# A change to a kernel

A Trainium2 kernel in Tile for eight cores. Each change is traced through the code before it is run; then its result is given, and at the end why.

## The inputs

From the reference program:

~~~python
D_MODEL = 1024
BATCH = 1
SEQ = 256
DEPTH = 2
CHUNK = 64
Q_BLOCK = 128
HEAD_DIM = 64
FOX_HEADS = 8
SB_HEADS = 8
FOX_WIDTH = FOX_HEADS * HEAD_DIM
SB_WIDTH = SB_HEADS * HEAD_DIM
BRANCH_WIDTH = FOX_WIDTH
N_BRANCHES = 2
IN_WIDTH = 3 * FOX_WIDTH + FOX_HEADS + 3 * SB_WIDTH + N_BRANCHES * D_MODEL
PEER_HEADS = 8
PEER_DK = 128
N_KEYS = 128
N_EXPERTS = N_KEYS * N_KEYS
PEER_TOPK = 16
PEER_BLOCK = 128
EPS = 1e-6
kernel_name = "hybrid_fox_stickbreak_peer_adaln"
_drawn_inputs = setup_float32
def setup_float32(seed: int = 0) -> dict:
    key = jax.random.key(0)
    ks = jax.random.split(key, 18)
    D = D_MODEL
    def nrm(k, shape, s):
        return jax.random.normal(k, shape, jnp.float32) * s
    return {
        "x": nrm(ks[0], (BATCH, SEQ, D), 1.0),
        "c": nrm(ks[1], (BATCH, D), 1.0),
        "ada_w": nrm(ks[2], (DEPTH, D, 6 * D), 0.5 * D ** -0.5),
        "ada_b": nrm(ks[3], (DEPTH, 6 * D), 0.02),
        "attn_norm": 1.0 + nrm(ks[4], (DEPTH, D), 0.02),
        "ffn_norm": 1.0 + nrm(ks[5], (DEPTH, D), 0.02),
        "w_in": nrm(ks[6], (DEPTH, D, IN_WIDTH), D ** -0.5),
        "fox_bf": jnp.linspace(1.0, 5.0, FOX_HEADS, dtype=jnp.float32)[None, :]
                  + nrm(ks[7], (DEPTH, FOX_HEADS), 0.1),
        "fox_q_gain": 1.0 + nrm(ks[8], (DEPTH, HEAD_DIM), 0.02),
        "fox_k_gain": 1.0 + nrm(ks[9], (DEPTH, HEAD_DIM), 0.02),
        "w_branch": nrm(ks[10], (DEPTH, N_BRANCHES, BRANCH_WIDTH, D), BRANCH_WIDTH ** -0.5),
        "w_out": nrm(ks[11], (DEPTH, D, D), D ** -0.5),
        "peer_wq": nrm(ks[12], (DEPTH, D, PEER_HEADS * PEER_DK), D ** -0.5),
        "peer_k1": nrm(ks[13], (DEPTH, PEER_HEADS, N_KEYS, PEER_DK // 2), (PEER_DK // 2) ** -0.5),
        "peer_k2": nrm(ks[14], (DEPTH, PEER_HEADS, N_KEYS, PEER_DK // 2), (PEER_DK // 2) ** -0.5),
        "peer_u": nrm(ks[15], (DEPTH, N_EXPERTS, D), D ** -0.5),
        "peer_v": nrm(ks[16], (DEPTH, N_EXPERTS, D), 1.0),
    }
def setup_float32(seed=0):
    import zlib
    import numpy as np
    out = dict(_drawn_inputs(seed))
    spreads = {}
    factors = {'attn_norm': 3.087, 'fox_q_gain': 5.63, 'fox_k_gain': 5.832}
    for name, (base, spread) in spreads.items():
        noise = np.random.default_rng([zlib.crc32(name.encode()), seed]).standard_normal(out[name].shape)
        drawn = base * np.exp(spread * noise) if base else spread * noise
        out[name] = __import__('jax').numpy.asarray(drawn.astype(out[name].dtype))
    for name, factor in factors.items():
        out[name] = (out[name] * factor).astype(out[name].dtype)
    return out
def setup_inputs():
    return {k: jnp.asarray(v).astype(jnp.bfloat16) for k, v in setup_float32(0).items()}
~~~

## The kernel

This version passes the check below. Lines that stand in the diff are not repeated here, as marked.

~~~python
import numpy as np
import concourse.bass as bass
import concourse.tile as tile
from concourse import mybir
ACT = mybir.ActivationFunctionType
ALU = mybir.AluOpType
AX = mybir.AxisListType
F32 = mybir.dt.float32
BF16 = mybir.dt.bfloat16
F16 = mybir.dt.float16
U32 = mybir.dt.uint32
I32 = mybir.dt.int32
# ... lines 13 to 21 stand in the diff
        "peer_v": (None, eight, None),
    }
def _constants():
    p = np.arange(128)
    ident = np.eye(128)
    foxmask = np.concatenate([np.zeros((128, 128)), np.where(p[None, :] > p[:, None], NEG, 0.0)], 1)
    tri = (p[:, None] <= p[None, :]).astype(np.float64)
    lneg = -(p[:, None] >= p[None, :]).astype(np.float64)
    strict = (p[:, None] < p[None, :]).astype(np.float64)
# ... lines 31 to 42 stand in the diff
        o += c.shape[1]
    return np.concatenate(cols, 1).astype(np.float32), offs
def kernel(tc, ins, outs):
    nc = tc.nc
    out = outs[0]
    pid = nc.partition_id()
    V, S, G, T = nc.vector, nc.scalar, nc.gpsimd, nc.tensor
    from contextlib import ExitStack
    with ExitStack() as es:
        cp = es.enter_context(tc.sbuf_pool(name="const", bufs=1))
        wp = es.enter_context(tc.sbuf_pool(name="w", bufs=1))
        st = es.enter_context(tc.sbuf_pool(name="st", bufs=2))
        wk = es.enter_context(tc.sbuf_pool(name="wk", bufs=1))
        sm = es.enter_context(tc.sbuf_pool(name="sm", bufs=2))
        ps = es.enter_context(tc.psum_pool(name="ps", bufs=1))
        def pst(shape, dt, tag, bufs):
            return ps.tile(shape, dt, name=tag, tag=tag, bufs=bufs)
        xown = wk.tile([128, 2, 128], BF16, name="xown", tag="xown")
        nc.sync.dma_start(out=xown[:], in_=ins["x"][0, :, bass.ds(pid * 128, 128)].rearrange("(a p) d -> p a d", p=128))
        cnp, offs = _constants()
        ctab = nc.inline_tensor(cnp)
        cf = cp.tile([128, cnp.shape[1]], F32, name="cf")
        nc.scalar.dma_start(out=cf[:], in_=ctab[:, :])
        def csl(i):
# ... lines 67 to 80 stand in the diff
        V.memset(negones_f[:], -1.0)
        invd = cp.tile([128, 8], F32, name="invd")
        V.memset(invd[:], 1.0 / 1024)
        inv64 = cp.tile([64, 64], F32, name="inv64")
# ... lines 85 to 111 stand in the diff
                nc.sync.dma_start(out=win[:, :, dst0:dst0 + n], in_=src[:, :, bass.ds(pid * n + off, n)])
            for g in range(2):
# ... lines 114 to 132 stand in the diff
        def load_u(l):
            uT = wp.tile([128, 8, 2048], BF16, name="uT", tag="uT")
            for c8 in range(8):
                un = st.tile([128, 2, 1024], BF16, name="un", tag="un", bufs=3)
                nc.sync.dma_start(out=un[:], in_=ins["peer_u"][l, c8 * 256:(c8 + 1) * 256, :].rearrange("(i p) d -> p i d", p=128))
                for dk in range(0, 8, 4):
                    pt = pst([128, 4, 256], BF16, "tr", 2)
                    for d4 in range(4):
                        for i in range(2):
                            T.transpose(pt[:, d4, i * 128:(i + 1) * 128],
                                        un[:, i, (dk + d4) * 128:(dk + d4 + 1) * 128], ident)
                    dst = uT[:, dk:dk + 4, c8 * 256:(c8 + 1) * 256]
                    if dk == 0:
                        V.tensor_copy(dst, pt[:])
                    else:
                        S.copy(dst, pt[:])
            return uT
        def load_v(l):
            v = wp.tile([128, 16, 1024], BF16, name="vw", tag="vw")
            for q in range(2):
                nc.sync.dma_start(out=v[:, q * 8:(q + 1) * 8, :],
                                  in_=ins["peer_v"][l, q * 1024:(q + 1) * 1024, :].rearrange("(i p) d -> p i d", p=128))
            return v
        def allgather(dst, src):
            with tc.collective(replica_groups=GROUPS, shared_outs=[dst], sems=1) as cc:
                inc = cc.remote_dma_broadcast_einops(dst, src, remote_sem=cc.sems[0], repeat="R p f -> S p R f")
                cc.wait_inc(cc.sems[0], 16, acquire=[dst])
        def alltoall(dst, src):
# ... lines 161 to 196 stand in the diff
        xres = wk.tile([128, 256], F32, name="xres", tag="xres", bufs=2)
        V.tensor_copy(xres[:], pt[:].rearrange("p a t -> p (a t)"))
        def split(l, name, tag, src):
            if l == 0:
                t = wk.tile([128, 2, 256], BF16, name=name, tag=tag)
                S.copy(t[:, 0, :], src)
                V.tensor_tensor(t[:, 1, :], src, t[:, 0, :], op=ALU.subtract)
            else:
                t = wk.tile([128, 1, 256], F16, name=name, tag=tag)
                V.tensor_copy(t[:, 0, :], src)
            return t
        def gather(l, name, src):
            P = 2 if l == 0 else 1
            t = wk.tile([128, 8, P, 256], BF16 if l == 0 else F16, name=name, tag="gat", bufs=2)
            allgather(t[:].rearrange("p r a f -> p r (a f)"), src[:].rearrange("p a f -> p (a f)"))
            return t
        def norm_mod(l, w2, xres):
            sq = wk.tile([128, 256], F32, name="sq", tag="r")
            V.tensor_tensor(sq[:], xres[:], xres[:], op=ALU.mult)
            pm = pst([128, 512], F32, "mm", 4)
            T.matmul(pm[0:1, 0:256], lhsT=invd[:, 0:1], rhs=sq[:], start=True, stop=True)
            part = wk.tile([1, 256], F32, name="part", tag="part")
            V.tensor_copy(part[:], pm[0:1, 0:256])
            parts = wk.tile([8, 256], F32, name="parts", tag="parts")
            with tc.collective(replica_groups=GROUPS, shared_outs=[parts[:]], sems=1) as cc:
                cc.remote_dma_broadcast_einops(parts[:], part[:], remote_sem=cc.sems[0], repeat="R p f -> S (R p) f")
                cc.wait_inc(cc.sems[0], 16, acquire=[parts[:]])
# ... lines 224 to 239 stand in the diff
            KP = [(k, a) for k in range(8) for a in range(P)]
            pqk = pst([128, 2, 256], F32, "mm", 4)
            for j in range(2):
                for k, a in KP:
                    T.matmul(pqk[:, j, :], lhsT=win[:, k, j * 128:(j + 1) * 128], rhs=h[:, k, a, :],
                             start=(k + a == 0), stop=(k == 7 and a == P - 1))
            pv = pst([128, 2, 256], F32, "mm", 4)
            for a in range(2):
                for k, b in KP:
                    T.matmul(pv[:, a, 0:129], lhsT=h[:, k, b, a * 128:(a + 1) * 128], rhs=win[:, k, 256:385],
                             start=(k + b == 0), stop=(k == 7 and b == P - 1))
            qk = wk.tile([128, 2, 256], F32, name="qk", tag="qk")
            S.mul(qk[64:128, 0, :], pqk[64:128, 0, :], 0.125)
            V.tensor_copy(qk[64:128, 1, :], pqk[64:128, 1, :])
            sq2 = wk.tile([64, 2, 256], F32, name="sq2", tag="sq2")
            S.square(sq2[:], pqk[0:64, :, :])
            pn = pst([128, 512], F32, "mm", 4)
            T.matmul(pn[0:64, :], lhsT=inv64[:], rhs=sq2[:].rearrange("p a t -> p (a t)"), start=True, stop=True)
            rq = wk.tile([64, 2, 256], F32, name="rq", tag="sq2")
            S.activation(rq[:].rearrange("p a t -> p (a t)"), pn[0:64, :], ACT.Ln, bias=epsc[0:64, 0:1])
            S.activation(rq[:], rq[:], ACT.Exp, scale=-0.5)
            gq = sm.tile([64, 2], F32, name="gq", tag="gq")
            V.tensor_scalar_mul(gq[:, 0:1], cols[0:64, 52 + l:53 + l], 0.125)
            V.tensor_copy(gq[:, 1:2], cols[0:64, 54 + l:55 + l])
            for j in range(2):
                V.scalar_tensor_tensor(qk[0:64, j, :], in0=pqk[0:64, j, :], scalar=gq[:, j:j + 1], in1=rq[:, j, :],
                                       op0=ALU.mult, op1=ALU.mult)
            vb = wk.tile([128, 2, 128], AD, name="vb", tag="vb")
            S.copy(vb[:], pv[:, :, 0:128])
            fu = sm.tile([128, 2], F32, name="fu", tag="fu")
            V.tensor_scalar(fu[:], pv[:, :, 128], bft[:, l:l + 1], -1.0, op0=ALU.add, op1=ALU.mult)
            fe = sm.tile([128, 2], F32, name="fe", tag="fe")
            V.tensor_scalar_min(fe[:], fu[:], 40.0)
            S.activation(fe[:], fe[:], ACT.Exp)
            S.activation(fe[:], fe[:], ACT.Ln, bias=1.0)
            nf = sm.tile([128, 2], F32, name="nf", tag="nf")
            V.tensor_tensor(nf[:], fu[:], fe[:], op=ALU.max)
# ... lines 277 to 283 stand in the diff
            V.tensor_scalar_min(az[:], pz[:, 0:384], 40.0)
            S.activation(az[:], az[:], ACT.Exp)
            S.activation(az[:], az[:], ACT.Ln, bias=1.0)
            sp = wk.tile([128, 384], F32, name="sp", tag="sp")
            V.tensor_tensor(sp[:], pz[:, 0:384], az[:], op=ALU.max)
            V.tensor_tensor(sp[:], sp[:], c_m01, op=ALU.mult)
            T.matmul(pz[:, 0:256], lhsT=c_lneg, rhs=sp[:, 0:256], start=False, stop=True, skip_group_check=True)
            T.matmul(pz[:, 128:256], lhsT=negones_f[:], rhs=sp[:, 256:384], start=False, stop=True, skip_group_check=True)
            T.matmul(pz[:, 256:384], lhsT=c_lneg, rhs=sp[:, 256:384], start=False, stop=True, skip_group_check=True)
# ... lines 293 to 299 stand in the diff
            T.matmul(pS0[:, 0:128], lhsT=ident, rhs=foxmask[:, 128:256], start=False, stop=True)
            T.matmul(pS[:, 128:384], lhsT=qk[0:64, 0, 128:256], rhs=qk[0:64, 1, :], start=True, stop=False)
            T.matmul(pS[:, 128:256], lhsT=nfb[:, 0, :], rhs=c_tri, start=False, stop=False, skip_group_check=True)
            T.matmul(pS[:, 256:384], lhsT=nfb[:, 0, :], rhs=ones_f[:], start=False, stop=False, skip_group_check=True)
            T.matmul(pS[:, 256:384], lhsT=nfb[:, 1, :], rhs=c_tri, start=False, stop=False, skip_group_check=True)
            T.matmul(pS[:, 128:384], lhsT=ident, rhs=foxmask, start=False, stop=True)
            pf = wk.tile([128, 384], AD, name="pf", tag="pf")
            nm = sm.tile([128, 2], F32, name="nm", tag="nm")
            ss = sm.tile([128, 2], F32, name="ss", tag="ss")
            for a, (lo, hi) in enumerate([(0, 128), (128, 384)]):
                pSa = pS if a else pS0
                V.tensor_reduce(nm[:, a:a + 1], pSa[:, lo:hi], axis=AX.X, op=ALU.max, negate=True)
                S.activation(pf[:, lo:hi], pSa[:, lo:hi], ACT.Exp, bias=nm[:, a:a + 1], accum_out=ss[:, a:a + 1])
            V.reciprocal(ss[:], ss[:])
            for a, (lo, hi) in enumerate([(0, 128), (128, 384)]):
                V.tensor_scalar_mul(pf[:, lo:hi], pf[:, lo:hi], ss[:, a:a + 1])
            ptf = pst([128, 3, 128], AD, "tr", 2)
            idt = csl(0) if l == 0 else ident16[:]
            T.transpose(ptf[:, 0, :], pf[:, 0:128], idt)
            T.transpose(ptf[:, 1, :], pf[:, 128:256], idt)
            T.transpose(ptf[:, 2, :], pf[:, 256:384], idt)
            pTf = wk.tile([128, 384], AD, name="pTf", tag="pTf")
            V.tensor_copy(pTf[:], ptf[:].rearrange("p a t -> p (a t)"))
            pyt = pst([128, 512], F32, "mm", 4)
            pyt2 = pst([128, 512], F32, "mm", 4)
            yT = wk.tile([128, 256], F32, name="yT", tag="yT")
            for g, (pp, pt) in enumerate([(pTf, pyt), (pTs, pyt2)]):
                sl = slice(64 * g, 64 * g + 64)
                T.matmul(pt[sl, 0:256], lhsT=vb[:, 0, sl], rhs=pp[:, 0:256], start=True, stop=True)
                T.matmul(pt[sl, 128:256], lhsT=vb[:, 1, sl], rhs=pp[:, 256:384], start=False, stop=True, skip_group_check=True)
                if g == 0:
                    V.tensor_copy(yT[sl, :], pt[sl, 0:256])
                else:
                    S.copy(yT[sl, :], pt[sl, 0:256])
            pg = pst([128, 2, 256], F32, "mm", 4)
            for g in range(2):
                for k, a in KP:
# ... lines 337 to 346 stand in the diff
            pbs = [pb0, pb1]
            for g in range(2):
                sl = slice(64 * g, 64 * g + 64)
                for hh, a in KP:
                    T.matmul(pbs[g][:, 0:256], lhsT=wb[sl, hh, :], rhs=yall[sl, hh, a, :],
                             start=(hh + a == 0), stop=(hh == 7 and a == P - 1))
            mg = gate
            V.tensor_tensor(mg[:, 0, :], pbs[0][:, 0:256], gate[:, 0, :], op=ALU.mult)
            V.tensor_tensor(mg[:, 1, :], pbs[1][:, 0:256], gate[:, 1, :], op=ALU.mult)
            V.tensor_tensor(mg[:, 0, :], mg[:, 0, :], mg[:, 1, :], op=ALU.add)
            mall = gather(l, "mall", split(l, "mp", "hp", mg[:, 0, :]))
            po = pst([128, 512], F32, "mm", 4)
            for k, a in KP:
                T.matmul(po[:, 0:256], lhsT=wo[:, k, :], rhs=mall[:, k, a, :], start=(k + a == 0), stop=(k == 7 and a == P - 1))
            xres2 = wk.tile([128, 256], F32, name="xres", tag="xres", bufs=2)
# ... lines 362 to 503 stand in the diff
        for a in range(2):
            T.transpose(pt[:, a, :], xb[:, a * 128:(a + 1) * 128], ident)
        xo = wk.tile([128, 256], BF16, name="xo", tag="xo")
        V.tensor_copy(xo[:], pt[:].rearrange("p a d -> p (a d)"))
        oall = wk.tile([128, 8, 256], BF16, name="oall", tag="gat", bufs=2)
        allgather(oall[:], xo[:])
        ov = oall[:].rearrange("p r (a d) -> p a r d", a=2)
        for a in range(2):
            nc.sync.dma_start(out=out[0, a * 128:(a + 1) * 128, :].rearrange("p (r d) -> p r d", r=8), in_=ov[:, a, :, :])
~~~

## The check

Each version is built for the chip and then run in the instruction-level simulator with its race detector on. The run must end, and the outputs must be finite and agree with the reference within bounds. A version can fail by a data race, a semaphore race, a deadlock, NaN or inf, wrong values, a read of memory that it has not written, or a refusal by the build. The simulator fills memory that was never written with NaN and refuses most reads of bytes that still belong to an earlier tile. Tile gives a tile its slot at its first write; tiles of one tag take their slots in the order in which the code first writes them, while other ready work may be reordered; a deadlock over slots is found when the kernel is built.

## Change 1, to the kernel above

~~~diff
--- before.py
+++ after.py
@@ -13,9 +13,14 @@
 GROUPS = [list(range(8))]
 EPS = 1e-6
 NEG = -1.0e30
+LOW = 400
 def input_shard_spec():
     eight = ("core_a", "core_b", "hbm")
     return {
+        "ada_w": (None, eight, None),
+        "peer_wq": (None, None, eight),
+        "peer_k1": (None, eight, None, None),
+        "peer_k2": (None, eight, None, None),
         "w_branch": (None, None, None, eight),
         "w_out": (None, None, eight),
         "peer_u": (None, eight, None),
@@ -31,12 +36,7 @@
     m01 = np.concatenate([strict, np.ones((128, 128)), strict], 1)
     mneg = np.where(m01 > 0, 0.0, NEG)
     iota16 = np.tile(np.arange(16), (128, 1))
-    h4 = p // 32
-    mask8 = np.zeros((128, 2, 8))
-    for hg in range(2):
-        mask8[p, hg, hg * 4 + h4] = 1.0
-    dsel = (p[:, None] % 32 == np.arange(32)[None, :]).astype(np.float64)
-    cols = [ident, foxmask, tri, lneg, m01, mneg, iota16, mask8.reshape(128, 16), dsel]
+    cols = [ident, foxmask, tri, lneg, m01, mneg, iota16]
     offs, o = [], 0
     for c in cols:
         offs.append((o, c.shape[1]))
@@ -67,14 +67,14 @@
             return cf[:, offs[i][0]:offs[i][0] + offs[i][1]]
         c_tri, c_lneg, c_m01, c_mneg = csl(2), csl(3), csl(4), csl(5)
         cbm = {}
-        for i in (0, 1, 6, 7, 8):
+        for i in (0, 1, 6):
             cbm[i] = cp.tile([128, offs[i][1]], BF16, name=f"cb{i}")
             V.tensor_copy(cbm[i][:], csl(i))
         def cbl(i):
             return cbm[i][:]
         ident16 = cp.tile([128, 128], F16, name="ident16")
         V.tensor_copy(ident16[:], csl(0))
-        ident, foxmask, iota16, mask8, dsel = cbl(0), cbl(1), cbl(6), cbl(7), cbl(8)
+        ident, foxmask, iota16 = cbl(0), cbl(1), cbl(6)
         ones_f = cp.tile([128, 128], F32, name="ones_f")
         V.memset(ones_f[:], 1.0)
         negones_f = cp.tile([128, 128], F32, name="negones_f")
@@ -85,27 +85,34 @@
         V.memset(inv64[:], 1.0 / 64)
         epsc = cp.tile([128, 1], F32, name="epsc")
         V.memset(epsc[:], EPS)
-        iotaE = cp.tile([128, 128, 8], BF16, name="iotaE")
-        G.iota(iotaE[:], pattern=[[1, 128], [0, 8]], base=0, channel_multiplier=0,
+        epsl = cp.tile([128, 1], F32, name="epsl")
+        V.memset(epsl[:], EPS)
+        def log_exp_table(after):
+            S.add_instruction(mybir.InstLoadActFuncSet(name=nc.get_next_instruction_name(), act_func_set_id=6,
+                                                       ins=[S.lower_ap(after)], outs=[S.lower_ap(epsl[:])]))
+        log_exp_table(epsl[:])
+        iotaE = cp.tile([128, 128, 16], BF16, name="iotaE")
+        G.iota(iotaE[:], pattern=[[1, 128], [0, 16]], base=0, channel_multiplier=0,
                allow_small_or_imprecise_dtypes=True)
         rows = cp.tile([64, 128], BF16, name="rows")
         V.memset(rows[:], 0.0)
-        nc.sync.dma_start(out=rows[0:12, :], in_=ins["ada_b"][:, :].rearrange("l (m q) -> (l m) q", q=1024)[:, bass.ds(pid * 128, 128)])
-        nc.sync.dma_start(out=rows[12:14, :], in_=ins["attn_norm"][:, bass.ds(pid * 128, 128)])
-        nc.sync.dma_start(out=rows[14:16, :], in_=ins["ffn_norm"][:, bass.ds(pid * 128, 128)])
-        nc.sync.dma_start(out=rows[44:52, :], in_=ins["c"][:, :].flatten().rearrange("(r p) -> r p", p=128))
-        nc.sync.dma_start(out=rows[52:54, 0:64], in_=ins["fox_q_gain"][:, :])
-        nc.sync.dma_start(out=rows[54:56, 0:64], in_=ins["fox_k_gain"][:, :])
+        rq_ = nc.scalar
+        rq_.dma_start(out=rows[44:45, :], in_=ins["c"][:, bass.ds(pid * 128, 128)])
+        rq_.dma_start(out=rows[0:12, :], in_=ins["ada_b"][:, :].rearrange("l (m q) -> (l m) q", q=1024)[:, bass.ds(pid * 128, 128)])
+        rq_.dma_start(out=rows[12:14, :], in_=ins["attn_norm"][:, bass.ds(pid * 128, 128)])
+        rq_.dma_start(out=rows[14:16, :], in_=ins["ffn_norm"][:, bass.ds(pid * 128, 128)])
+        rq_.dma_start(out=rows[52:54, 0:64], in_=ins["fox_q_gain"][:, :])
+        rq_.dma_start(out=rows[54:56, 0:64], in_=ins["fox_k_gain"][:, :])
         prow = pst([128, 64], BF16, "tr", 2)
         T.transpose(prow[:], rows[:], ident[0:64, 0:64])
         cols = cp.tile([128, 64], F32, name="cols")
         V.tensor_copy(cols[:], prow[:])
-        cin = cols[:, 44:52]
+        cin = cols[:, 44:45]
         bft = cp.tile([128, 2], BF16, name="bft")
         nc.sync.dma_start(out=bft[:], in_=ins["fox_bf"][:, bass.ds(pid, 1)].rearrange("l o -> (l o)").partition_broadcast(128))
         def load_w(l):
             w = {}
-            win = wp.tile([128, 8, 642], BF16, name="win", tag="win")
+            win = wp.tile([128, 8, 642], BF16, name="win", tag="win", bufs=2)
             src = ins["w_in"][l, :, :].rearrange("(k p) n -> p k n", p=128)
             for dst0, off, n in [(0, 0, 64), (64, 1544, 64), (128, 512, 64), (192, 2056, 64),
                                  (256, 1024, 64), (320, 2568, 64), (384, 1536, 1)]:
@@ -114,19 +121,23 @@
                 nc.sync.dma_start(out=win[:, :, 386 + 128 * g:386 + 128 * (g + 1)],
                                   in_=src[:, :, bass.ds(pid * 128 + (3080 + 1024 * g), 128)])
             w["win"] = win
-            wb = wp.tile([128, 8, 128], BF16, name="wb", tag="wb")
+            wb = wp.tile([128, 8, 128], BF16, name="wb", tag="wb", bufs=2)
             for g in range(2):
                 nc.sync.dma_start(out=wb[64 * g:64 * g + 64, :, :],
                                   in_=ins["w_branch"][l, g, :, :].rearrange("(h d) c -> d h c", d=64))
             w["wb"] = wb
-            wo = wp.tile([128, 8, 128], BF16, name="wo", tag="wo")
+            wo = wp.tile([128, 8, 128], BF16, name="wo", tag="wo", bufs=2)
             nc.sync.dma_start(out=wo[:], in_=ins["w_out"][l, :, :].rearrange("(k p) c -> p k c", p=128))
             w["wo"] = wo
-            kk = wp.tile([128, 8, 128], BF16, name="kk", tag="kk")
-            nc.sync.dma_start(out=kk[:, :, 0:64], in_=ins["peer_k1"][l, :, :, :].rearrange("h n d -> n h d"))
-            nc.sync.dma_start(out=kk[:, :, 64:128], in_=ins["peer_k2"][l, :, :, :].rearrange("h n d -> n h d"))
-            w["kk"] = kk
-            wq = wp.tile([128, 8, 1024], BF16, name="wq", tag="wq")
+            kk = wp.tile([128, 128], BF16, name="kk", tag="kk", bufs=2)
+            nc.sync.dma_start(out=kk[:, 0:64], in_=ins["peer_k1"][l, 0, :, :])
+            nc.sync.dma_start(out=kk[:, 64:128], in_=ins["peer_k2"][l, 0, :, :])
+            pk = pst([128, 4, 256], BF16, "tr", 2)
+            T.transpose(pk[:, 0, 0:128], kk[:], ident)
+            kT = wp.tile([128, 128], F32 if l == 0 else BF16, name="kT", tag="kT%d" % l)
+            S.copy(kT[:], pk[:, 0, 0:128])
+            w["kT"] = kT
+            wq = wp.tile([128, 8, 128], BF16, name="wq", tag="wq", bufs=2)
             nc.sync.dma_start(out=wq[:], in_=ins["peer_wq"][l, :, :].rearrange("(k p) c -> p k c", p=128))
             w["wq"] = wq
             return w
@@ -161,36 +172,43 @@
             with tc.collective(replica_groups=GROUPS, shared_outs=[dst], sems=1) as cc:
                 inc = cc.remote_dma_broadcast_einops(dst, src, remote_sem=cc.sems[0], rearrange="R p S f -> S p R f")
                 cc.wait_inc(cc.sems[0], 16, acquire=[dst])
-        ce = cp.tile([128, 8], F32, name="ce")
+        ce = cp.tile([128, 1], F32, name="ce")
         V.tensor_scalar(ce[:], cin, -1.0, 80.0, op0=ALU.mult, op1=ALU.min)
         S.activation(ce[:], ce[:], ACT.Exp)
         V.tensor_scalar_add(ce[:], ce[:], 1.0)
         V.reciprocal(ce[:], ce[:])
         V.tensor_tensor(ce[:], ce[:], cin, op=ALU.mult)
-        sc = cp.tile([128, 8, 2], BF16, name="sc")
-        V.tensor_copy(sc[:, :, 0], ce[:])
-        V.tensor_tensor(sc[:, :, 1], ce[:], sc[:, :, 0], op=ALU.subtract)
+        sc = cp.tile([128, 2], BF16, name="sc")
+        V.tensor_copy(sc[:, 0:1], ce[:])
+        V.tensor_tensor(sc[:, 1:2], ce[:], sc[:, 0:1], op=ALU.subtract)
         mine = cp.tile([128, 2, 6], F32, name="mine")
         amul = cp.tile([128, 2, 2], F32, name="amul")
-        def modulation(l):
-            pm = pst([128, 512], F32, "mm", 4)
-            for m2 in range(3):
-                aw = st.tile([128, 8, 256], BF16, name="aw", tag="un", bufs=3)
-                for m in range(2):
-                    nc.sync.dma_start(out=aw[:, :, m * 128:(m + 1) * 128],
-                                      in_=ins["ada_w"][l, :, bass.ds(pid * 128 + (m2 * 2 + m) * 1024, 128)].rearrange("(k p) n -> p k n", p=128))
-                for m in range(2):
-                    mm = m2 * 2 + m
-                    for k in range(8):
-                        T.matmul(pm[:, 2 * mm:2 * mm + 2], lhsT=aw[:, k, m * 128:(m + 1) * 128], rhs=sc[:, k, :],
-                                 start=(k == 0), stop=(k == 7))
-            pmv = pm[:, 0:12].rearrange("p (m a) -> p m a", a=2)
-            V.tensor_tensor(mine[:, l, :], pmv[:, :, 0], cols[:, 6 * l:6 * l + 6], op=ALU.add)
-            V.tensor_tensor(mine[:, l, :], mine[:, l, :], pmv[:, :, 1], op=ALU.add)
+        def load_ada(l):
+            aws = []
+            for q in range(3):
+                aw = st.tile([128, 2048], BF16, name="aw", tag="un", bufs=3)
+                nc.sync.dma_start(out=aw[:], in_=ins["ada_w"][l, :, q * 2048:(q + 1) * 2048])
+                aws.append(aw)
+            return aws
+        def modulation(l, aw):
+            pm = pst([128, 8, 6, 2], F32, "mm", 4)
+            for m in range(6):
+                for r in range(8):
+                    j = m * 8 + r
+                    T.matmul(pm[:, r, m, :], lhsT=aw[j // 16][:, (j % 16) * 128:(j % 16 + 1) * 128], rhs=sc[:], start=True, stop=True)
+            mp = sm.tile([128, 8, 6], F32, name="mpart", tag="mpart")
+            S.copy(mp[:], pm[:, :, :, 0])
+            V.tensor_tensor(mp[:], mp[:], pm[:, :, :, 1], op=ALU.add)
+            mr = sm.tile([128, 8, 6], F32, name="mrecv", tag="mrecv")
+            alltoall(mr[:], mp[:])
+            V.tensor_reduce(mine[:, l, :], mr[:].rearrange("p r m -> p m r"), axis=AX.X, op=ALU.add)
+            V.tensor_tensor(mine[:, l, :], mine[:, l, :], cols[:, 6 * l:6 * l + 6], op=ALU.add)
             for w2 in range(2):
                 V.scalar_tensor_tensor(amul[:, l, w2:w2 + 1], in0=mine[:, l, 3 * w2 + 1:3 * w2 + 2], scalar=1.0,
                                        in1=cols[:, 12 + 2 * w2 + l:13 + 2 * w2 + l], op0=ALU.add, op1=ALU.mult)
-        modulation(0)
+        aw0 = load_ada(0)
+        Ws = [load_w(0)]
+        modulation(0, aw0)
         pt = pst([128, 2, 128], BF16, "tr", 2)
         for a in range(2):
             T.transpose(pt[:, a, :], xown[:, a, :], ident)
@@ -224,16 +242,20 @@
             pm2 = pst([128, 512], F32, "mm", 4)
             T.matmul(pm2[:, 0:256], lhsT=ones_f[0:8, :], rhs=parts[:], start=True, stop=True)
             r = wk.tile([128, 256], F32, name="r", tag="r")
-            S.activation(r[:], pm2[:, 0:256], ACT.Ln, bias=epsc[:, 0:1])
+            S.activation(r[:], pm2[:, 0:256], ACT.Ln, bias=epsl[:, 0:1])
             S.activation(r[:], r[:], ACT.Exp, scale=-0.5)
             V.tensor_tensor(r[:], xres[:], r[:], op=ALU.mult)
             V.tensor_scalar(r[:], r[:], amul[:, l, w2:w2 + 1], mine[:, l, 3 * w2:3 * w2 + 1], op0=ALU.mult, op1=ALU.add)
             return gather(l, "h", split(l, "hp", "hp", r[:]))
         for l in range(2):
-            W = load_w(l)
-            uT = load_u(l)
+            W = Ws[l]
+            with tc.high_priority(offset=-LOW):
+                uT = load_u(l)
             vw = load_v(l)
-            win, wb, wo, wq, kk = W["win"], W["wb"], W["wo"], W["wq"], W["kk"]
+            if l == 0:
+                aw1 = load_ada(1)
+                Ws.append(load_w(1))
+            win, wb, wo, wq, kT = W["win"], W["wb"], W["wo"], W["wq"], W["kT"]
             h = norm_mod(l, 0, xres)
             P = 2 if l == 0 else 1
             AD = F32 if l == 0 else F16
@@ -277,7 +299,7 @@
             nfb = wk.tile([128, 2, 128], F32, name="nfb", tag="nfb")
             for a in range(2):
                 V.tensor_scalar_mul(nfb[:, a, :], ones_f[:], nf[:, a:a + 1])
-            pz = pst([128, 512], F32, "az", 1)
+            pz = pst([128, 512], F32, "big", 2)
             T.matmul(pz[:, 0:256], lhsT=qk[64:128, 1, 0:128], rhs=qk[64:128, 0, :], start=True, stop=True)
             T.matmul(pz[:, 256:384], lhsT=qk[64:128, 1, 128:256], rhs=qk[64:128, 0, 128:256], start=False, stop=True, skip_group_check=True)
             az = wk.tile([128, 384], F32, name="az_s", tag="az_s")
@@ -293,7 +315,7 @@
             V.scalar_tensor_tensor(az[:], in0=pz[:, 0:384], scalar=0.0, in1=c_mneg, op0=ALU.min, op1=ALU.add)
             pTs = wk.tile([128, 384], AD, name="pTs", tag="pTs")
             S.activation(pTs[:], az[:], ACT.Exp)
-            pS = pst([128, 512], F32, "aS", 1)
+            pS = pst([128, 512], F32, "big", 2)
             pS0 = pst([128, 512], F32, "mm", 4)
             T.matmul(pS0[:, 0:128], lhsT=qk[0:64, 0, 0:128], rhs=qk[0:64, 1, 0:128], start=True, stop=False)
             T.matmul(pS0[:, 0:128], lhsT=nfb[:, 0, :], rhs=c_tri, start=False, stop=False)
@@ -337,10 +359,11 @@
                     T.matmul(pg[:, g, :], lhsT=win[:, k, 386 + 128 * g:386 + 128 * (g + 1)], rhs=h[:, k, a, :],
                              start=(k + a == 0), stop=(k == 7 and a == P - 1))
             gate = wk.tile([128, 2, 256], F32, name="gate", tag="gate")
-            V.tensor_scalar(gate[:], pg[:], -1.0, 80.0, op0=ALU.mult, op1=ALU.min)
+            V.tensor_scalar(gate[:], pg[:], -1.0, 40.0, op0=ALU.mult, op1=ALU.min)
             S.activation(gate[:], gate[:], ACT.Exp)
-            V.tensor_scalar_add(gate[:], gate[:], 1.0)
-            V.reciprocal(gate[:], gate[:])
+            S.activation(gate[:], gate[:], ACT.Ln, bias=1.0)
+            V.scalar_tensor_tensor(gate[:], in0=pg[:], scalar=-1.0, in1=gate[:], op0=ALU.mult, op1=ALU.max)
+            S.activation(gate[:], gate[:], ACT.Exp, scale=-1.0)
             yall = gather(l, "yall", split(l, "yp", "hp", yT[:]))
             pb0 = pst([128, 512], F32, "mm", 4)
             pb1 = pst([128, 512], F32, "mm", 4)
@@ -362,142 +385,140 @@
             V.scalar_tensor_tensor(xres2[:], in0=po[:, 0:256], scalar=mine[:, l, 2:3], in1=xres[:], op0=ALU.mult, op1=ALU.add)
             xres = xres2
             h = norm_mod(l, 1, xres)
-            hown = wk.tile([128, 8, P, 32], BF16 if l == 0 else F16, name="hown", tag="hown")
-            V.tensor_copy(hown[:].rearrange("p k a t -> p (k a) t"), h[:].rearrange("p k a t -> p (k a) t")[:, :, bass.ds(pid * 32, 32)])
-            kT = wk.tile([128, 8, 128], F32 if l == 0 else BF16, name="kT", tag="kT")
-            pk = pst([128, 8, 128], BF16, "tr", 2)
-            for hh in range(8):
-                T.transpose(pk[:, hh, :], kk[:, hh, :], ident)
-            S.copy(kT[:], pk[:])
-            pq = pst([128, 8, 32], F32, "mm", 4)
-            for hh in range(8):
-                for k, a in KP:
-                    T.matmul(pq[:, hh, :], lhsT=wq[:, k, hh * 128:(hh + 1) * 128], rhs=hown[:, k, a, :],
-                             start=(k + a == 0), stop=(k == 7 and a == P - 1))
-            qT = wk.tile([128, 8, 32], AD, name="qT", tag="qT")
-            S.copy(qT[:], pq[:])
-            X = wk.tile([128, 3, 2, 16], BF16, name="X", tag="X")
-            vv = wk.tile([128, 2, 2, 16], F32, name="vv", tag="vv")
-            ii = wk.tile([128, 2, 2, 16], U32, name="ii", tag="ii")
-            jj = wk.tile([128, 2, 16], U32, name="jj", tag="jj")
-            tv = wk.tile([128, 2, 16], F32, name="tv", tag="tv")
-            for hg in range(2):
-                psA = pst([128, 512], F32, "mm", 4)
-                psB = pst([128, 512], F32, "mm", 4)
+            pq = pst([128, 512], F32, "mm", 4)
+            for k, a in KP:
+                T.matmul(pq[:, 0:256], lhsT=wq[:, k, :], rhs=h[:, k, a, :], start=(k + a == 0), stop=(k == 7 and a == P - 1))
+            qT = wk.tile([128, 256], AD, name="qT", tag="qT")
+            S.copy(qT[:, 0:128], pq[:, 0:128])
+            V.tensor_copy(qT[:, 128:256], pq[:, 128:256])
+            scs = []
+            for tg in range(2):
+                psA = pst([128, 2, 256], F32, "mm", 4)
+                for f in range(2):
+                    sl = slice(64 * f, 64 * f + 64)
+                    T.matmul(psA[:, f, 0:128], lhsT=qT[sl, tg * 128:(tg + 1) * 128], rhs=kT[sl, :], start=True, stop=True)
                 sc2 = wk.tile([128, 2, 128], F32, name="sc2", tag="sc2", bufs=2)
-                for f, pp in enumerate([psA, psB]):
-                    sl = slice(64 * f, 64 * f + 64)
-                    for h4 in range(4):
-                        T.matmul(pp[32 * h4:32 * h4 + 32, 0:128], lhsT=qT[sl, hg * 4 + h4, :], rhs=kT[sl, hg * 4 + h4, :],
-                                 start=True, stop=True, tile_position=(64 * f, 32 * h4))
-                    S.copy(sc2[:, f, :], pp[:, 0:128])
-                tmp = wk.tile([128, 2, 128], F32, name="tmp", tag="tmp")
+                S.copy(sc2[:], psA[:, :, 0:128])
+                scs.append(sc2)
+            def choose(tg):
+                sc2 = scs[tg]
+                vv = wk.tile([128, 2, 16], F32, name="vv", tag="vv", bufs=2)
+                ii = wk.tile([128, 2, 16], U32, name="ii", tag="ii", bufs=2)
+                jj = wk.tile([128, 16], U32, name="jj", tag="jj", bufs=2)
+                tv = wk.tile([128, 16], F32, name="tv", tag="tv", bufs=2)
+                tmp = wk.tile([128, 2, 128], F32, name="tmp", tag="tmp", bufs=2)
                 for f in range(2):
-                    V.max(vv[:, hg, f, 0:8], sc2[:, f, :])
-                    V.match_replace(tmp[:, f, :], in_to_replace=vv[:, hg, f, 0:8], in_values=sc2[:, f, :], imm_value=-3.0e38)
-                    V.max(vv[:, hg, f, 8:16], tmp[:, f, :])
-                    V.max_index(ii[:, hg, f, 0:8], vv[:, hg, f, 0:8], sc2[:, f, :])
-                    V.max_index(ii[:, hg, f, 8:16], vv[:, hg, f, 8:16], tmp[:, f, :])
+                    V.max(vv[:, f, 0:8], sc2[:, f, :])
+                    V.match_replace(tmp[:, f, :], in_to_replace=vv[:, f, 0:8], in_values=sc2[:, f, :], imm_value=-3.0e38)
+                    V.max(vv[:, f, 8:16], tmp[:, f, :])
+                    V.max_index(ii[:, f, 0:8], vv[:, f, 0:8], sc2[:, f, :])
+                    V.max_index(ii[:, f, 8:16], vv[:, f, 8:16], tmp[:, f, :])
                 cand = wk.tile([128, 16, 16], F32, name="cand", tag="cand")
-                V.tensor_tensor(cand[:], vv[:, hg, 0, :].unsqueeze(2).to_broadcast([128, 16, 16]),
-                                vv[:, hg, 1, :].unsqueeze(1).to_broadcast([128, 16, 16]), op=ALU.add)
+                V.tensor_tensor(cand[:], vv[:, 0, :].unsqueeze(2).to_broadcast([128, 16, 16]),
+                                vv[:, 1, :].unsqueeze(1).to_broadcast([128, 16, 16]), op=ALU.add)
                 cf2 = cand[:].rearrange("p a b -> p (a b)")
-                cnd2 = wk.tile([128, 256], F32, name="cnd2", tag="tmp")
-                V.max(tv[:, hg, 0:8], cf2)
-                V.match_replace(cnd2[:], in_to_replace=tv[:, hg, 0:8], in_values=cf2, imm_value=-3.0e38)
-                V.max(tv[:, hg, 8:16], cnd2[:])
-                V.max_index(jj[:, hg, 0:8], tv[:, hg, 0:8], cf2)
-                V.max_index(jj[:, hg, 8:16], tv[:, hg, 8:16], cnd2[:])
-            j12 = wk.tile([128, 2, 2, 16], U32, name="j12", tag="j12")
-            V.tensor_single_scalar(j12[:, :, 0, :], jj[:], 4, op=ALU.logical_shift_right)
-            V.tensor_single_scalar(j12[:, :, 1, :], jj[:], 15, op=ALU.bitwise_and)
-            j12f = wk.tile([128, 4, 16], BF16, name="j12f", tag="j12f")
-            V.tensor_copy(j12f[:], j12[:].rearrange("p a b c -> p (a b) c"))
-            iif = wk.tile([128, 4, 16], BF16, name="iif", tag="iif")
-            V.tensor_copy(iif[:], ii[:].rearrange("p a b c -> p (a b) c"))
-            oh = wk.tile([128, 4, 16, 16], BF16, name="oh", tag="oh")
-            for z in range(4):
-                V.tensor_tensor(oh[:, z, :, :], j12f[:, z, :].unsqueeze(2).to_broadcast([128, 16, 16]),
-                                iota16.unsqueeze(1).to_broadcast([128, 16, 16]), op=ALU.is_equal)
-                V.tensor_tensor(oh[:, z, :, :], oh[:, z, :, :], iif[:, z, :].unsqueeze(1).to_broadcast([128, 16, 16]), op=ALU.mult)
-            ef = wk.tile([128, 4, 16], F32, name="ef", tag="ef")
-            V.tensor_reduce(ef[:], oh[:], axis=AX.X, op=ALU.add)
-            for f in range(2):
-                V.tensor_copy(X[:, f, :, :], ef[:].rearrange("p (a b) c -> p a b c", b=2)[:, :, f, :])
-            ge = wk.tile([128, 2, 16], F32, name="ge", tag="ge")
-            gs = sm.tile([128, 2], F32, name="gs", tag="gs")
-            for hg in range(2):
-                V.tensor_scalar(ge[:, hg, :], tv[:, hg, :], tv[:, hg, 0:1], None, op0=ALU.subtract)
-            S.activation(ge[:], ge[:], ACT.Exp)
-            V.tensor_reduce(gs[:], ge[:], axis=AX.X, op=ALU.add)
-            V.reciprocal(gs[:], gs[:])
-            for hg in range(2):
-                V.tensor_scalar_mul(X[:, 2, hg, :], ge[:, hg, :], gs[:, hg:hg + 1])
-            pe = pst([128, 3, 32], F32, "mm", 4)
-            Y = wk.tile([128, 3, 2, 8, 16], BF16, name="Y", tag="Y")
-            for f in range(3):
-                for hg in range(2):
-                    V.tensor_tensor(Y[:, f, hg, :, :], X[:, f, hg, :].unsqueeze(1).to_broadcast([128, 8, 16]),
-                                    mask8[:, hg * 8:(hg + 1) * 8].unsqueeze(2).to_broadcast([128, 8, 16]), op=ALU.mult)
-                    T.matmul(pe[:, f, :], lhsT=Y[:, f, hg, :, :].rearrange("p a b -> p (a b)"), rhs=dsel,
-                             start=(hg == 0), stop=(hg == 1))
-            eT = wk.tile([128, 3, 32], BF16, name="eT", tag="eT")
-            V.tensor_copy(eT[:], pe[:])
-            Gs = wk.tile([128, 128, 32], F16, name="Gs", tag="Gs")
-            for hf in range(4):
-                ts_ = slice(8 * hf, 8 * hf + 8)
-                oA = wk.tile([128, 128, 8], BF16, name="oA", tag="oA")
-                oB = wk.tile([128, 128, 8], BF16, name="oB", tag="oB")
-                V.tensor_tensor(oB[:], iotaE[:], eT[:, 1, ts_].unsqueeze(1).to_broadcast([128, 128, 8]), op=ALU.is_equal)
-                V.tensor_tensor(oA[:], iotaE[:], eT[:, 0, ts_].unsqueeze(1).to_broadcast([128, 128, 8]), op=ALU.is_equal)
-                V.tensor_tensor(oA[:], oA[:], eT[:, 2, ts_].unsqueeze(1).to_broadcast([128, 128, 8]), op=ALU.mult)
-                for t4 in range(2):
+                cnd2 = wk.tile([128, 256], F32, name="cnd2", tag="tmp", bufs=2)
+                V.max(tv[:, 0:8], cf2)
+                V.match_replace(cnd2[:], in_to_replace=tv[:, 0:8], in_values=cf2, imm_value=-3.0e38)
+                V.max(tv[:, 8:16], cnd2[:])
+                V.max_index(jj[:, 0:8], tv[:, 0:8], cf2)
+                V.max_index(jj[:, 8:16], tv[:, 8:16], cnd2[:])
+                X = wk.tile([128, 3, 16], BF16, name="X", tag="X", bufs=2)
+                ge = sm.tile([128, 16], F32, name="ge", tag="ge")
+                gs = sm.tile([128, 2], F32, name="gs", tag="gs")
+                V.tensor_scalar_mul(gs[:, 1:2], tv[:, 0:1], -1.0)
+                S.activation(ge[:], tv[:], ACT.Exp, bias=gs[:, 1:2], accum_out=gs[:, 0:1])
+                j12 = wk.tile([128, 2, 16], U32, name="j12", tag="j12", bufs=2)
+                V.tensor_single_scalar(j12[:, 0, :], jj[:], 4, op=ALU.logical_shift_right)
+                V.tensor_single_scalar(j12[:, 1, :], jj[:], 15, op=ALU.bitwise_and)
+                j12f = wk.tile([128, 2, 16], BF16, name="j12f", tag="j12f", bufs=2)
+                V.tensor_copy(j12f[:], j12[:])
+                iif = wk.tile([128, 2, 16], BF16, name="iif", tag="iif", bufs=2)
+                V.tensor_copy(iif[:], ii[:])
+                oh = wk.tile([128, 2, 16, 16], BF16, name="oh", tag="oh")
+                for z in range(2):
+                    V.tensor_tensor(oh[:, z, :, :], j12f[:, z, :].unsqueeze(2).to_broadcast([128, 16, 16]),
+                                    iota16.unsqueeze(1).to_broadcast([128, 16, 16]), op=ALU.is_equal)
+                    V.tensor_tensor(oh[:, z, :, :], oh[:, z, :, :], iif[:, z, :].unsqueeze(1).to_broadcast([128, 16, 16]), op=ALU.mult)
+                ef = wk.tile([128, 2, 16], F32, name="ef", tag="ef", bufs=2)
+                V.tensor_reduce(ef[:], oh[:], axis=AX.X, op=ALU.add)
+                V.tensor_copy(X[:, 0:2, :], ef[:])
+                V.reciprocal(gs[:, 0:1], gs[:, 0:1])
+                V.tensor_scalar_mul(X[:, 2, :], ge[:], gs[:, 0:1])
+                pX = pst([128, 3, 128], F32, "mm", 4)
+                for f in range(3):
+                    T.matmul(pX[0:16, f, :], lhsT=X[:, f, :], rhs=ident, start=True, stop=True)
+                xs = wk.tile([16, 8, 3, 16], BF16, name="xs", tag="xs", bufs=2)
+                S.copy(xs[:].rearrange("j s f t -> j f s t"), pX[0:16, :, :].rearrange("j f (s t) -> j f s t", s=8))
+                eT = wk.tile([128, 3, 16], BF16, name="eT", tag="eT", bufs=2)
+                with tc.collective(replica_groups=GROUPS, shared_outs=[eT[:]], sems=1) as cc:
+                    cc.remote_dma_broadcast_einops(eT[:].rearrange("p f t -> p (f t)"), xs[:].rearrange("j s f t -> j s (f t)"),
+                                                   remote_sem=cc.sems[0], rearrange="R j S f -> S (R j) f")
+                    cc.wait_inc(cc.sems[0], 16, acquire=[eT[:]])
+                return eT
+            def spread(tg, eT):
+                oA = wk.tile([128, 128, 16], BF16, name="oA", tag="oA")
+                oB = wk.tile([128, 128, 16], BF16, name="oB", tag="oB")
+                def bc(f):
+                    return eT[:, f, :].unsqueeze(1).to_broadcast([128, 128, 16])
+                V.tensor_tensor(oB[:], iotaE[:], bc(1), op=ALU.is_equal)
+                V.tensor_tensor(oA[:], iotaE[:], bc(0), op=ALU.is_equal)
+                V.tensor_tensor(oA[:], oA[:], bc(2), op=ALU.mult)
+                Gs = wk.tile([128, 128, 16], F16, name="Gs", tag="Gs")
+                for t4 in range(4):
                     pG = pst([128, 4, 128], F32, "mm", 4)
                     for t in range(4):
                         T.matmul(pG[:, t, :], lhsT=oB[:, :, t4 * 4 + t], rhs=oA[:, :, t4 * 4 + t], start=True, stop=True)
-                    t0 = hf * 8 + t4 * 4
-                    dst = Gs[:, :, t0:t0 + 4].rearrange("p e t -> p t e")
+                    dst = Gs[:, :, t4 * 4:t4 * 4 + 4].rearrange("p e t -> p t e")
                     if t4 % 2 == 0:
                         V.tensor_copy(dst, pG[:])
                     else:
                         S.copy(dst, pG[:])
-            Gr = wk.tile([128, 8, 512], F16, name="Gr", tag="Gr")
-            alltoall(Gr[:], Gs[:].rearrange("p (s i) t -> p s (i t)", s=8))
-            act = wk.tile([128, 16, 256], BF16, name="act", tag="act")
+                Gr = wk.tile([128, 8, 256], F16, name="Gr", tag="Gr", bufs=2)
+                alltoall(Gr[:], Gs[:].rearrange("p (s i) t -> p s (i t)", s=8))
+                return Gr
+            eTs = [choose(0), choose(1)]
+            Grs = [spread(0, eTs[0])]
+            act = wk.tile([128, 2, 16, 128], BF16, name="act", tag="act")
             for i2 in range(8):
-                pH = pst([128, 2, 256], F32, "mm", 4)
+                pH = pst([128, 2, 256], F32, "big", 2)
                 for d in range(2):
                     i = i2 * 2 + d
                     for k in range(8):
                         T.matmul(pH[:, d, :], lhsT=uT[:, k, i * 128:(i + 1) * 128], rhs=h[:, k, 0, :],
                                  start=(k == 0), stop=(k == 7))
-                S.activation(act[:, i2 * 2:i2 * 2 + 2, :], pH[:], ACT.Gelu)
-            grv = Gr[:].rearrange("p r (i t) -> p r i t", i=16)
-            for i in range(16):
-                av = act[:, i, :].rearrange("p (r t) -> p r t", r=8)
-                V.tensor_tensor(av, av, grv[:, :, i, :], op=ALU.mult)
-            ys = wk.tile([128, 8, 256], BF16, name="ys", tag="ys")
-            for d2 in range(4):
-                py = pst([128, 2, 256], F32, "mm", 4)
-                for d in range(2):
-                    dk = d2 * 2 + d
-                    for i in range(16):
-                        T.matmul(py[:, d, :], lhsT=vw[:, i, dk * 128:(dk + 1) * 128], rhs=act[:, i, :],
+                S.activation(act[:, :, 2 * i2:2 * i2 + 2, :].rearrange("p a d t -> p d a t"),
+                             pH[:].rearrange("p d (a t) -> p d a t", a=2), ACT.Gelu)
+            if l == 0:
+                modulation(1, aw1)
+                log_exp_table(act[:, 1, 15, 0:1])
+            xres2 = wk.tile([128, 256], F32, name="xres", tag="xres", bufs=2)
+            for tg in range(2):
+                if tg == 1:
+                    Grs.append(spread(1, eTs[1]))
+                grv = Grs[tg][:].rearrange("p r (i t) -> p r i t", i=16)
+                for q in range(4):
+                    av = act[:, tg, q * 4:(q + 1) * 4, :].rearrange("p i (r t) -> p r i t", r=8)
+                    V.tensor_tensor(av, av, grv[:, :, q * 4:(q + 1) * 4, :], op=ALU.mult)
+                ys = wk.tile([128, 1024], BF16, name="ys", tag="ys")
+                pys = []
+                for dh in range(2):
+                    py = pst([128, 512], F32, "big", 2)
+                    pys.append(py)
+                for i in range(16):
+                    for dh in range(2):
+                        T.matmul(pys[dh][:], lhsT=act[:, tg, i, :], rhs=vw[:, i, dh * 512:(dh + 1) * 512],
                                  start=(i == 0), stop=(i == 15))
-                if d2 % 2 == 0:
-                    V.tensor_copy(ys[:, d2 * 2:d2 * 2 + 2, :], py[:])
-                else:
-                    S.copy(ys[:, d2 * 2:d2 * 2 + 2, :], py[:])
-            yr = wk.tile([128, 8, 256], BF16, name="yr", tag="gat", bufs=2)
-            alltoall(yr[:], ys[:])
-            pr = pst([128, 512], F32, "mm", 4)
-            for r in range(8):
-                T.matmul(pr[:, 0:256], lhsT=ident, rhs=yr[:, r, :], start=(r == 0), stop=(r == 7))
-            xres2 = wk.tile([128, 256], F32, name="xres", tag="xres", bufs=2)
-            V.scalar_tensor_tensor(xres2[:], in0=pr[:, 0:256], scalar=mine[:, l, 5:6], in1=xres[:], op0=ALU.mult, op1=ALU.add)
+                V.tensor_copy(ys[:, 0:512], pys[0][:])
+                S.copy(ys[:, 512:1024], pys[1][:])
+                yr = wk.tile([128, 8, 128], BF16, name="yr", tag="yr", bufs=2)
+                alltoall(yr[:], ys[:].rearrange("p (s d) -> p s d", s=8))
+                pr = pst([128, 512], F32, "mm", 4)
+                for r in range(8):
+                    T.matmul(pr[:, 0:128], lhsT=yr[:, r, :], rhs=ident, start=(r == 0), stop=(r == 7))
+                ts_ = slice(tg * 128, (tg + 1) * 128)
+                V.scalar_tensor_tensor(xres2[:, ts_], in0=pr[:, 0:128], scalar=mine[:, l, 5:6], in1=xres[:, ts_], op0=ALU.mult, op1=ALU.add)
             xres = xres2
-            if l == 0:
-                modulation(1)
         xb = wk.tile([128, 256], BF16, name="xb", tag="xb")
         V.tensor_copy(xb[:], xres[:])
         pt = pst([128, 2, 128], BF16, "tr", 2)
~~~

### Trace

1. The diff, in order.
   - Shard spec: `ada_w` and `peer_k1`/`peer_k2` split on dim 1, `peer_wq` on columns.
   - Constants: `mask8` and `dsel` go; `cbm` covers 0, 1, 6.
   - `epsl`, `log_exp_table` (set 6) added; `iotaE` becomes `[128,128,16]`.
   - `rows` DMAs move to the ACT queue; row 44 holds this core's 128 values of `c`.
   - `load_w`: `bufs=2`, `kk` `[128,128]`, `kT` per layer through tag "tr", `wq` `[128,8,128]`.
   - `ce`, `sc` shrink; `load_ada` uses tag "un"; `modulation` does partial products, `alltoall`, reduce.
   - The Ln bias in `norm_mod` is `epsl`; `load_u` gets low priority; layer 1 weights load during layer 0.
   - `pz`, `pS` share tag "big" (2); the gate uses Exp, Ln, Exp.
   - PEER: one head per core; both halves' scores go into one PSUM tile `psA`; `choose`, `spread`, `act` `[128,2,16,128]`, `py` in "big", `yr` in its own tag.

2. Names and constants. `csl(2)` to `csl(5)` keep their indices because the removed entries stood at the end. Uses of `mask8`, `dsel`, `hown` and `qT[sl, hg*4+h4, :]` are removed with their blocks. Nothing dangling in the printed lines.

3. Does `modulation` compute the same vector? Local `ada_w` is `[2,128,6144]`; `aw` has three tiles of 2048 columns. For m=0, r=0, j=0: tile 0, columns 0 to 127. For m=2, r=5, j=21: tile 1, columns 640 to 767, global 2688 = 2·1024+5·128. For m=5, r=7, j=47: tile 2, columns 1920 to 2047. Column r of `mp` goes to core r, and `V.tensor_reduce` over r sums the eight contraction pieces. `sc` is computed from this core's 128 values of `c`, matching its rows. Each matmul with `start=True` clears bits in the bank, not data, per the Trainium skill's PSUM page, and none accumulates. All have K=128, so one row tile. Values hold.

4. Who writes `epsl` before the Ln? `V.memset(epsl[:], EPS)`, with the table load naming it as input and output only for ordering. The second load, after Gelu, takes `act[:, 1, 15, 0:1]`, written at i2=7, and again lists `epsl` as output, so layer 1's Ln follows it. Layer 1 needs no Exp after its Gelu: both `choose` calls come earlier in the code. What set 6 contains is not printed; nothing here contradicts its name.

5. PSUM slots: "tr" 2, "mm" 4, "big" 2 make eight banks. Every tile fits 2 KiB: `pk` is 4·256·2 = 2048 bytes, `psA` 2·256·4 = 2048, `pX` 1536. "big" is first written in the order pz, pS, eight pH, then py pairs; each pH leaves through Gelu, and both py leave through the copies to `ys`. Can the second pair block? `ys[:, 0:512]` and `ys[:, 512:1024]` evacuate the first pair without needing the second. No cycle.

6. Slots of "un": three `aw0`, eight `un`, three `aw1`, then eight `un`. `aw1` is released by `modulation(1, aw1)`, which comes before `load_u(1)` and needs no layer 1 result. Low priority on `load_u(0)` delays `aw1` but creates no loop, since its inputs are DMA and "tr" slots. `uT` and `vw` have one slot; layer 1's wait for layer 0's last matmul, which does not depend on them. Closed.

7. Routing in PEER. `X` is `[128,3,16]` for 128 tokens; matmul against `ident` gives `[16,3,128]`. `xs[j, s, f, t]` holds token s·16+t. The pattern "R j S f -> S (R j) f" puts core R's 16 rows at partitions 16R to 16R+15: R=0 at 0 to 15, R=7 at 112 to 127, filling all 128 of `eT`. `spread` contracts over these head-and-choice pairs, giving `[e2, e1]` per token. `alltoall` sends sixteen e1 to each owner; `av` as "p i (r t) -> p r i t" matches `grv[:, :, q*4:(q+1)*4, :]` in shape `[128,8,4,16]`. The indices agree.

8. Output side: `py` is `[token, 512]`, `yr[:, r, :]` is `[token, d]`, and `rhs=ident` transposes to `[d, token]`, as `xres` needs. Both halves of `xres2` are written, tg=0 then tg=1. Layout correct.

9. The score matmuls: `T.matmul(psA[:, f, 0:128], lhsT=qT[sl, tg * 128:(tg + 1) * 128], rhs=kT[sl, :], start=True, stop=True)` with `sl = slice(64 * f, 64 * f + 64)`. For tg=0, f=0 the operands start at partition 0, K=64; for f=1 they start at 64, K=64. By the Trainium skill's TensorE page the tile position's row follows where `lhsT` and `rhs` start in SBUF, so these are row tiles 0 and 64 of one tiling mode. Outputs: f=0 fills bytes 0 to 511 of a partition of the bank, f=1 bytes 1024 to 1535. The tile is exactly one 2 KiB bank, and both write all four quadrants.

10. Does disjointness in columns save them? The Trainium skill's PSUM page says two TensorE writes from different row tiles of one mode into one bank × quadrant collide: error 1004 at four or more fp32 columns, and software must synchronise them. Here there are 128 columns. The removed code kept `psA` and `psB` apart, one bank per half. Is there a wait between f=0 and f=1? The only consumer, `S.copy(sc2[:], psA[:, :, 0:128])`, comes after both; no other engine's instruction stands between them. Tile gives two TensorE instructions queue order only, which does not cover row tiles. For tg=1 the same pair repeats in another slot, and layer 1 repeats both in F16 by BF16.

11. Do other places share this shape? `pbs[g]` uses rows 64g, but `pb0` and `pb1` are separate tiles. `pz` begins with K=64 at rows 64 for both of its qk matmuls, one row tile; its later K=128 matmuls are of another mode. `pS` uses only rows 0 to 63 before K=128. So only `psA` mixes two row tiles of one mode in a bank.

12. Weighing: the rest of the change traces cleanly in layout, slots and coverage. The pair in `psA` is unordered on every schedule, because it sits back to back on TensorE with nothing between. Values would probably be right in a sequential model, so the race detector is what should object, at layer 0's first score tile. The forecast is a PSUM bank conflict.

Verdict before the run: it fails with a data race (chance of passing: 12 in 100).

### Result

The version failed with a data race.

~~~text
concourse.bass_interp.WorkerRaceCondition: Worker process crashed during simulation: 1 (exit code 1), 2 (exit code 1), 3 (exit code 1), 4 (exit code 1), 5 (exit code 1), 6 (exit code 1), 7 (exit code 1)
Worker 1 raised bass_rust.PsumBankConflict: PSUM bank conflict (core 0): PE WRITE(mm_807) and the earlier PE WRITE(mm_807) both use PSUM bank 2, partitions 0-31, and nothing orders them: the earlier instruction is PE instruction #718 and engine PE is only synchronized with PE instructions through #709. PSUM collision: two Tensor Engine matmuls from different row tiles (stationary operands at SBUF partitions 0 and 64, tiling mode 64x128) write the same PSUM bank quadrant (partitions 0-127 and 0-127) without ordering. The PE array runs different row tiles of one tiling mode concurrently; on trn2 [cut]
Prior Instruction I-808 :  PE Matmult wait:S[Activation_88]>=37 out=[dt.float32@mm_807_set:[[512, 128], [1, 128]]] in=[dt.float32@kT_198_set:[[128, 64], [1, 128]], dt.float32@qT_804_set:[[256, 64], [1, 128]]] start_tensor_calc=True stop_tensor_calc=True tile_size=(64, 128) tile_position=(0, 0)  layer=timed_kernel
Current Instruction I-809 :  PE Matmult out=[dt.float32@mm_807_set+256:[[512, 128], [1, 128]]] in=[dt.float32@kT_198_set+8192:[[128, 64], [1, 128]], dt.float32@qT_804_set+16384:[[256, 64], [1, 128]]] start_tensor_calc=True stop_tensor_calc=True tile_size=(64, 128) tile_position=(64, 0)  update:S[PE_88]+=6 layer=timed_kernel
Prior Instruction Traceback:
File "kernel.py", line 399, in kernel
T.matmul(psA[:, f, 0:128], lhsT=qT[sl, tg * 128:(tg + 1) * 128], rhs=kT[sl, :], start=True, stop=True)
Current Instruction Traceback:
File "kernel.py", line
~~~

## Trying a fix

Steps 9 and 10 found this fault. Instructions I-808 and I-809 are the f=0 and f=1 score matmuls: tile positions (0, 0) and (64, 0), mode 64x128, both writing `mm_807`, the second at +256, in bank 2. The earlier is PE #718, while synchronisation reaches only #709.

~~~diff
--- before.py
+++ after.py
@@ -394,10 +394,10 @@
             scs = []
             for tg in range(2):
-                psA = pst([128, 2, 256], F32, "mm", 4)
+                sc2 = wk.tile([128, 2, 128], F32, name="sc2", tag="sc2", bufs=2)
                 for f in range(2):
                     sl = slice(64 * f, 64 * f + 64)
-                    T.matmul(psA[:, f, 0:128], lhsT=qT[sl, tg * 128:(tg + 1) * 128], rhs=kT[sl, :], start=True, stop=True)
-                sc2 = wk.tile([128, 2, 128], F32, name="sc2", tag="sc2", bufs=2)
-                S.copy(sc2[:], psA[:, :, 0:128])
+                    psA = pst([128, 512], F32, "mm", 4)
+                    T.matmul(psA[:, 0:128], lhsT=qT[sl, tg * 128:(tg + 1) * 128], rhs=kT[sl, :], start=True, stop=True)
+                    S.copy(sc2[:, f, :], psA[:, 0:128])
                 scs.append(sc2)
             def choose(tg):
~~~

Each row tile now writes its own bank-sized tile, so the two matmuls either use different banks or are separated by the copy that releases the slot. Tag "mm" keeps four slots, and PSUM stays at eight banks. Two more "mm" tiles are written per layer, each released by its own copy into `sc2`, so no slot cycle appears. The remaining risk is a fault later than the first scores, in the routing collectives, the table loads or layer 1, none of which has been seen to pass. Chance of passing: 84 in 100.

The patched version passed the check.

The pass confirms that separate tiles for the two halves remove the conflict and that no second fault lay behind it in the simulator; the patched version was not run on a chip. The patch cures the fault. It gives up the shared score tile and the single copy per `tg`, which becomes two; the rest of the change stays. The printed lines show no other place to mend.

## Why change 1 failed

The rule that decides the case is in the PSUM page that step 10 cites: different row tiles of one tiling mode may not write one bank quadrant without ordering, and queue order does not supply it. Before the change, `psA` and `psB` were two live tiles, hence two banks. A chip would be harmed too: the page measured error 1004 at four or more fp32 columns per matmul, and here there are 128.

The trace in hindsight. The forecast before the first run was right, and steps 9 and 10 decided it. Step 12's "at layer 0's first score tile" fits: the message shows `qT_804_set` read at offsets 0 and 16384, so tg=0, and `kT_198_set` is F32, so layer 0. Step 4's remark on layer 1 holds for the order of the code: the gate and both `choose` calls come before layer 1's own Gelu, and after that Gelu no Exp is printed. Step 4 left the content of set 6 unseen. The pass of the patched version settles the doubts of steps 7 and 8 for the simulator only.

To carry over. When outputs of two matmuls are merged into one PSUM tile, compare the start partitions of their stationary operands: different row tiles of one tiling mode whose outputs share a 32-partition quadrant need separate banks or an ordering between them, even for disjoint columns.
